# A change to a kernel

A Trainium2 kernel in Tile for eight cores. Each change is traced through the code before it is run; then its result is given, and at the end why.

## The inputs

From the reference program:

~~~python
D_MODEL = 1024
BATCH = 1
SEQ = 1024
DEPTH = 1
GRID_W = 64
CTX_LEN = 256
DA_HEADS = 4
DA_HEAD_DIM = 64
DA_V_DIM = 2 * DA_HEAD_DIM
DA_WIDTH = DA_HEADS * DA_V_DIM
HG_HEADS = 4
HG_HEAD_DIM = 128
HG_WIDTH = HG_HEADS * HG_HEAD_DIM
MIX_WIDTH = DA_WIDTH + HG_WIDTH
IN_WIDTH = 3 * DA_WIDTH + 5 * HG_WIDTH
SPLITS = (DA_WIDTH, 2 * DA_WIDTH, 3 * DA_WIDTH, 3 * DA_WIDTH + HG_WIDTH,
          3 * DA_WIDTH + 2 * HG_WIDTH, 3 * DA_WIDTH + 3 * HG_WIDTH, 3 * DA_WIDTH + 4 * HG_WIDTH)
CTX_KV_END = 3 * DA_WIDTH + 3 * HG_WIDTH
CTX_SPLITS = (DA_WIDTH, 2 * DA_WIDTH, 2 * DA_WIDTH + HG_WIDTH, 2 * DA_WIDTH + 2 * HG_WIDTH)
CHUNK = 64
Q_BLOCK = 128
N_EXPERTS = 16
CAPACITY_FACTOR = 2
EXPERT_FF = 1024
ROPE_THETA = 10000.0
NORM_EPS = 1e-6
kernel_name = "hybrid_diffattn_hgrn2_ecmoe_dit_layer"
_drawn_inputs = setup_float32
def setup_float32(seed: int = 0) -> dict:
    key = jax.random.key(0)
    ks = jax.random.split(key, 24)
    D = D_MODEL
    def nrm(k, shape, scale):
        return jax.random.normal(k, shape, jnp.float32) * scale
    return {
        "x": nrm(ks[0], (BATCH, SEQ, D), 1.0),
        "c": nrm(ks[1], (BATCH, D), 1.0),
        "ctx": nrm(ks[2], (BATCH, CTX_LEN, D), 1.0),
        "c_ctx": nrm(ks[3], (D,), 1.0),
        "w_ada": nrm(ks[4], (DEPTH, D, 6 * D), 0.5 * D ** -0.5),
        "b_ada": nrm(ks[5], (DEPTH, 6 * D), 0.02),
        "norm_pre_mix": 1.0 + nrm(ks[6], (DEPTH, D), 0.05),
        "norm_post_mix": 1.0 + nrm(ks[7], (DEPTH, D), 0.05),
        "norm_pre_ffn": 1.0 + nrm(ks[8], (DEPTH, D), 0.05),
        "norm_post_ffn": 1.0 + nrm(ks[9], (DEPTH, D), 0.05),
        "w_in": nrm(ks[10], (DEPTH, D, IN_WIDTH), D ** -0.5),
        "da_lambda_q1": nrm(ks[11], (DEPTH, DA_HEAD_DIM), 0.1),
        "da_lambda_k1": nrm(ks[12], (DEPTH, DA_HEAD_DIM), 0.1),
        "da_lambda_q2": nrm(ks[13], (DEPTH, DA_HEAD_DIM), 0.1),
        "da_lambda_k2": nrm(ks[14], (DEPTH, DA_HEAD_DIM), 0.1),
        "da_subln": 1.0 + nrm(ks[15], (DEPTH, DA_V_DIM), 0.05),
        "hg_lower_bound": nrm(ks[16], (DEPTH + 1, 2, HG_WIDTH), 0.5),
        "hg_norm": 1.0 + nrm(ks[17], (DEPTH, HG_HEAD_DIM), 0.05),
        "w_out": nrm(ks[18], (DEPTH, MIX_WIDTH, D), MIX_WIDTH ** -0.5),
        "w_router": nrm(ks[19], (DEPTH, D, N_EXPERTS), D ** -0.5),
        "w_gate": nrm(ks[20], (DEPTH, N_EXPERTS, D, EXPERT_FF), D ** -0.5),
        "w_up": nrm(ks[21], (DEPTH, N_EXPERTS, D, EXPERT_FF), D ** -0.5),
        "w_down": nrm(ks[22], (DEPTH, N_EXPERTS, EXPERT_FF, D), EXPERT_FF ** -0.5),
    }
def setup_float32(seed=0):
    import zlib
    import numpy as np
    out = dict(_drawn_inputs(seed))
    spreads = {}
    factors = {'norm_post_ffn': 3.816,
     'da_lambda_k1': 2.731,
     'da_lambda_q2': 3.598,
     'da_lambda_k2': 4.412,
     'da_subln': 2.896}
    for name, (base, spread) in spreads.items():
        noise = np.random.default_rng([zlib.crc32(name.encode()), seed]).standard_normal(out[name].shape)
        drawn = base * np.exp(spread * noise) if base else spread * noise
        out[name] = jnp.asarray(drawn.astype(out[name].dtype))
    for name, factor in factors.items():
        out[name] = (out[name] * factor).astype(out[name].dtype)
    return out
def setup_inputs():
    return {k: jnp.asarray(v).astype(jnp.bfloat16) for k, v in setup_float32(0).items()}
~~~

## The kernel

This version passes the check below. Parts that the changes do not touch are left out, as marked.

~~~python
import numpy as np
import ml_dtypes
from concourse import mybir
import concourse.bass as bass
from concourse.kernels.custom_comms.mesh import (
    tile_mesh_allgather_device,
    tile_mesh_alltoall_device,
)
dt = mybir.dt
Alu = mybir.AluOpType
AF = mybir.ActivationFunctionType
AX = mybir.AxisListType
F16, F32, BF = dt.float16, dt.float32, dt.bfloat16
RG = [list(range(8))]
EPS = 1e-6
def input_shard_spec():
    a = ("core_a", "core_b", "hbm")
    return {
        "w_gate": (None, a, None, None),
        "w_up": (None, a, None, None),
        "w_down": (None, a, None, None),
    }
def _tables():
# ... lines 24 to 35 left out
    ident = np.eye(128)
# ... lines 37 to 39 left out
    sgn2 = np.stack([np.tile(np.array([[v, 0.5 - 0.5 * v, 0.5 + 0.5 * v, 0.0]]), (128, 1)) for v in (1.0, -1.0)]).astype(np.float32)
    s, r = np.arange(128)[:, None], np.arange(128)[None]
    same = s // 32 == r // 32
    mask = np.stack([np.tile(same & (s <= r), (1, 4)), np.tile(same & (s >= r), (1, 4))]).astype(np.uint16)
    tri = (s <= r).astype(np.float64)
    iot = np.tile(np.arange(128)[None], (128, 1))
    c16 = np.concatenate([ident, perm, tri, iot], 1).astype(np.float16)
    return rope, ropeq, sgn2, mask, c16, ident.astype(np.float32), ident.astype(ml_dtypes.bfloat16)
def kernel(tc, ins, outs):
    nc = tc.nc
    V, A, G, T = nc.vector, nc.scalar, nc.gpsimd, nc.tensor
# ... lines 51 to 62 left out
    with ExitStack() as st:
        P = st.enter_context(tc.sbuf_pool(name="persist", bufs=1))
        W = st.enter_context(tc.sbuf_pool(name="wts", bufs=1, side="right"))
        PS = st.enter_context(tc.psum_pool(name="ps", bufs=2))
        def big(name, dtype=F32):
            n = 1536 if dtype == F32 else 3072
            return PS.tile([128, n], dtype, name=name, tag="big")
        def small(name, dtype=F32):
            n = 512 if dtype == F32 else 1024
            return PS.tile([128, n], dtype, name=name, tag="s")
        def after(d, ev):
            tc.add_manual_dep(
                d.ins, ev.ins.name, mybir.DependencyInfo(mybir.DependencyClass.Sync, mybir.DependencyReason.DATA), reason="order"
            )
        def rsqrt(out, ss, scale, tmp):
            A.activation(tmp, ss, AF.Ln, bias=eps[:, 0:1], scale=scale)
            A.activation(out, tmp, AF.Exp, scale=-0.5)
        c16 = P.tile([128, 512], F16, name="c16")
        id32 = P.tile([128, 128], F32, name="id32")
        idb = P.tile([128, 128], BF, name="idb")
        sgn = P.tile([128, 4], F32, name="sgn")
        eps = P.tile([128, 1], F32, name="eps")
        ones16 = P.tile([128, 128], BF, name="ones16")
        rows = P.tile([84, 128], BF, name="rows")
        cols = P.tile([128, 84], F32, name="cols")
        ident, perm, tri, iot = (c16[:, i * 128 : (i + 1) * 128] for i in range(4))
# ... lines 89 to 91 left out
        zer = P.tile([128, 512], F16, name="zer")
        V.memset(zer[:], 0.0)
        one16 = P.tile([128, 128], F16, name="one16")
# ... lines 95 to 97 left out
        A0 = phI.enter_context(tc.sbuf_pool(name="pI", bufs=1, side="right"))
        phX = ExitStack()
        X0 = phX.enter_context(tc.sbuf_pool(name="pX", bufs=1))
        cin = X0.tile([128, 2], BF, name="cin")
        nc.scalar.dma_start(out=cin[:, 0:1], in_=ins["c"][0, bass.ds(pid * 128, 128)].unsqueeze(1))
        nc.scalar.dma_start(out=cin[:, 1:2], in_=ins["c_ctx"][bass.ds(pid * 128, 128)].unsqueeze(1))
        xown = P.tile([128, 1024], BF, name="xown")
        nc.sync.dma_start(out=xown[:], in_=ins["x"][0, bass.ds(pid * 128, 128), :])
        xcown = X0.tile([32, 1024], BF, name="xcown")
        nc.sync.dma_start(out=xcown[:], in_=ins["ctx"][0, bass.ds(pid * 32, 32), :])
        nc.sync.dma_start(out=c16[:], in_=c16_d[:, :])
        wa = X0.tile([128, 2048], BF, name="wa")
# ... lines 110 to 118 left out
        lamr = A0.tile([128, 4, 64], BF, name="lamr")
        for i, n in enumerate(("da_lambda_q1", "da_lambda_k1", "da_lambda_q2", "da_lambda_k2")):
            nc.gpsimd.dma_start(out=lamr[:, i, :], in_=ins[n][0:1, :].to_broadcast([128, 64]))
        junk = P.tile([128, 1024], BF, name="junk")
        wv = ins["w_in"][0].rearrange("(k p) x -> p k x", p=128)
        win = {}
        late = []
        def winload(n, off):
            win[n] = A0.tile([128, 8, 128], BF, name="w_" + n)
            return nc.sync.dma_start(out=win[n][:], in_=wv[:, :, bass.ds(off, 128)])
# ... lines 129 to 134 left out
        wr = P.tile([128, 8, 16], BF, name="wr")
        nc.sync.dma_start(out=wr[:], in_=ins["w_router"][0].rearrange("(k p) x -> p k x", p=128))
        def sigmoid_chain(dst, src, scale=-1.0):
            A.activation(dst, src, AF.Exp, scale=scale)
            V.tensor_scalar(out=dst, in0=dst, scalar1=1e18, scalar2=None, op0=Alu.min)
            A.activation(dst, dst, AF.Ln, bias=1.0)
            A.activation(dst, dst, AF.Exp, scale=-1.0)
        csg = X0.tile([128, 2], F32, name="csg")
        cs16 = A0.tile([128, 2], F16, name="cs16")
        sigmoid_chain(csg[:], cin[:])
        V.tensor_tensor(out=cs16[:], in0=csg[:], in1=cin[:], op=Alu.mult)
        ssx = P.tile([128, 2], F32, name="ssx")
        rx = P.tile([128, 2], F32, name="rx")
        rt = P.tile([128, 2], F32, name="rt")
        xro = X0.tile([128, 1024], F16, name="xro")
        xco = X0.tile([32, 1024], F16, name="xco")
        V.memset(ssx[:], 1.0)
        A.activation(junk[:], xown[:], AF.Square, accum_out=ssx[:, 0:1])
        j2 = X0.tile([32, 1024], BF, name="junk2")
# ... lines 154 to 157 left out
        V.tensor_scalar(out=xro[:], in0=xown[:], scalar1=rx[:, 0:1], scalar2=None, op0=Alu.mult)
        V.tensor_scalar(out=xco[:], in0=xcown[:], scalar1=rx[0:32, 1:2], scalar2=None, op0=Alu.mult)
        mine32 = [X0.tile([128, 320 + 32 * (1 - h)], F32, name=f"mine{h}") for h in range(2)]
        mine = [m_[:, 0:320].bitcast(F16) for m_ in mine32]
        recv32 = [X0.tile([128, 8, 320 + 32 * (1 - h)], F32, name=f"recv{h}") for h in range(2)]
        recv = [m_[:, :, 0:320].bitcast(F16) for m_ in recv32]
        def ag_x(h, stream):
            tile_mesh_allgather_device(tc, recv32[h][:], mine32[h][:], "R p f -> S p R f", replica_groups=RG, stream=stream)
        for h in range(2):
# ... lines 167 to 183 left out
        V.tensor_copy(out=cols[:], in_=pc[:, 0:84])
# ... lines 185 to 188 left out
        b1 = P.tile([128, 8], F32, name="b1")
        V.tensor_scalar(out=b1[:], in0=cols[:, 40:48], scalar1=1.0, scalar2=None, op0=Alu.add)
        mA = P.tile([128, 16, 2], F32, name="mA")
        gs1 = P.tile([128, 2, 8], F32, name="gs1")
        sh1 = P.tile([128, 2, 8], F32, name="sh1")
        V.tensor_reduce(out=mA[:].rearrange("p a b -> p (a b)"), in_=recv32[0][:, :, 320:352].rearrange("p r x -> p x r"), axis=AX.X, op=Alu.add)
        bcc = lambda a: a.unsqueeze(1).to_broadcast([128, 2, 8])
        V.tensor_tensor(out=gs1[:], in0=mA[:, 8:16, :].rearrange("p k c -> p c k"), in1=bcc(b1[:]), op=Alu.add)
        V.tensor_tensor(out=gs1[:], in0=gs1[:], in1=bcc(cols[:, 0:8]), op=Alu.mult)
        V.tensor_tensor(out=sh1[:], in0=mA[:, 0:8, :].rearrange("p k c -> p c k"), in1=bcc(cols[:, 32:40]), op=Alu.add)
        hT = A0.tile([128, 8, 1280], F16, name="hT")
# ... lines 200 to 214 left out
        hTo = P.tile([128, 8, 128], F16, name="hTo")
# ... lines 216 to 220 left out
        wvi = A0.tile([128, 8, 256], BF, name="wvi")
        late.append(nc.sync.dma_start(out=wvi[:, :, 0:128], in_=wv[:, :, bass.ds(hd * 128 + 1024, 128)]))
        late.append(nc.sync.dma_start(out=wvi[:, :, 128:256], in_=wv[:, :, bass.ds(hd * 128 + 2560, 128)]))
        rope = A0.tile([128, 2, 1024], F16, name="rope")
        late.append(nc.sync.dma_start(out=rope[:], in_=rope_d[:, :, :]))
        ropeq = A0.tile([128, 2, 512], F16, name="ropeq")
        late.append(nc.sync.dma_start(out=ropeq[:], in_=ropeq_d.rearrange("d p c t -> p d c t")[:, bass.ds(dr, 1)].rearrange("p d c t -> p (d c) t")))
        late.append(winload("hq", hd * 128 + 3072))
        wa2 = W.tile([128, 8192], BF, name="wa2", tag="w_gate0")
        late.append(nc.sync.dma_start(out=wa2[:, 0:4096], in_=ins["w_ada"][0, bass.ds(pid * 128, 128), 2048:6144]))
        wg_in = wa2[:, 4096:8192].rearrange("p (k x) -> p k x", k=8)
        late.append(nc.sync.dma_start(out=wg_in, in_=wv[:, :, 3584:4096]))
        def wload(pool, n, e_, tag=None):
            w_ = pool.tile([128, 8, 1024], BF, name=f"{n}{e_}", tag=tag or f"{n}{e_}")
            src = ins["w_out"][0] if n == "w_out" else ins[n][0, e_]
            src = src.rearrange("(k p) f -> p k f", p=128)
            for q_ in range(2):
                i_ = nc.sync.dma_start(out=w_[:, 4 * q_ : 4 * q_ + 4], in_=src[:, 4 * q_ : 4 * q_ + 4])
                late.append(i_)
            return w_
        wo = wload(W, "w_out", 0)
# ... lines 242 to 244 left out
        SEG = ((0, 512), (512, 512), (1024, 256))
        H0 = phA.enter_context(tc.sbuf_pool(name="pH", bufs=1, reuse_waits="tile"))
        def mm(ps, w, lo, n, ks=range(8)):
            for k in ks:
                for o in range(0, n, 512):
                    w_ = min(512, n - o)
                    T.matmul(ps[:, o : o + w_], lhsT=w[:, k, :], rhs=hT[:, k, lo + o : lo + o + w_], start=(k == 0), stop=(k == 7))
        msk = H0.tile([128, 512], dt.uint16, name="msk")
        nc.gpsimd.dma_start(out=msk[:], in_=mask_d.rearrange("d p f -> p d f")[:, bass.ds(dr, 1), :].rearrange("p d f -> p (d f)"))
        zps, kps = big("zps"), big("kps")
        for ks in (range(4), range(4, 8)):
            mm(zps, win["f"], 0, 1280, ks)
            mm(kps, win["k"], 0, 1280, ks)
        lbc = P.tile([128, 3], F32, name="lbc")
        V.tensor_tensor(out=lbc[:, 0:1], in0=cols[:, 83:84], in1=cols[:, 82:83], op=Alu.subtract)
        A.activation(lbc[:, 0:1], lbc[:, 0:1], AF.Exp)
        V.tensor_scalar(out=lbc[:, 0:1], in0=lbc[:, 0:1], scalar1=1e18, scalar2=1.0, op0=Alu.min, op1=Alu.add)
        V.reciprocal(out=lbc[:, 0:1], in_=lbc[:, 0:1])
        V.tensor_scalar(out=lbc[:, 1:2], in0=lbc[:, 0:1], scalar1=-1.0, scalar2=1.0, op0=Alu.mult, op1=Alu.add)
        V.tensor_scalar(out=lbc[:, 2:3], in0=lbc[:, 0:1], scalar1=1.0, scalar2=-1.0, op0=Alu.mult, op1=Alu.add)
        e = H0.tile([128, 1284], F32, name="e", tag="f32", bufs=3)[:, 0:1280]
        sigmoid_chain(e[:], zps[:, 0:1280])
        kT = H0.tile([128, 1280], F16, name="kT")
        kraw = H0.tile([128, 1024], F16, name="kraw", tag="kq")
        A.activation(kraw[:], kps[:, 256:1280], AF.Copy)
        V.tensor_copy(out=kT[:, 0:256], in_=kps[:, 0:256])
        lf = H0.tile([128, 1284], F32, name="lf", tag="f32", bufs=3)[:, 0:1280]
        A.activation(lf[:], e[:], AF.Ln, bias=lbc[:, 0:1], scale=lbc[:, 1:2])
        kk = H0.tile([128, 1280], F16, name="kk")
        lfs = H0.tile([128, 1284], F32, name="lfs", tag="f32", bufs=3)
        V.memset(lfs[:, 0:2], 0.0)
        V.memset(lfs[:, 1282:1284], 0.0)
        V.tensor_scalar(out=lfs[:, 2:1282], in0=lf[:], scalar1=-5.4, scalar2=sgn[:, 0:1], op0=Alu.max, op1=Alu.mult)
        zero = P.tile([128, 1], F32, name="zero")
        V.memset(zero[:], 0.0)
        E = H0.tile([128, 1282], F32, name="E")
        V.tensor_tensor_scan(out=E[:], data0=lfs[:, bass.ds(1 - dr, 1282)], data1=zero[:, 0:1].to_broadcast([128, 1282]), initial=0.0, op0=Alu.add, op1=Alu.add)
# ... lines 282 to 284 left out
        for k in range(8):
            T.matmul(qps[:, 0:512], lhsT=win["q"][:, k, :], rhs=hTq[:, k, :, bass.ds(dr * 64, 64)], start=(k == 0), stop=(k == 7))
        qraw = H0.tile([128, 512], F16, name="qraw", tag="qo")
        A.activation(qraw[:], qps[:, 0:512], AF.Copy)
        def rope_apply(dst, raw, cs, sn):
            pr = small("pr")
            T.matmul(pr[:], lhsT=perm, rhs=raw, start=True, stop=True)
            t1 = H0.tile([128, 512], F16, name="rt1", tag="rt1", bufs=2)
            t2 = H0.tile([128, 512], F16, name="rt2", tag="rt2", bufs=2)
            V.tensor_tensor(out=t1[:], in0=pr[:], in1=sn, op=Alu.mult)
            G.tensor_tensor(out=t2[:], in0=raw, in1=cs, op=Alu.mult)
            V.tensor_tensor(out=dst, in0=t1[:], in1=t2[:], op=Alu.add)
        qT = H0.tile([128, 512], F16, name="qT")
        rope_apply(qT[:], qraw[:], ropeq[:, 0], ropeq[:, 1])
        for i in range(2):
            rope_apply(kT[:, 256 + 512 * i : 768 + 512 * i], kraw[:, 512 * i : 512 * i + 512], rope[:, 0, 512 * i : 512 * i + 512], rope[:, 1, 512 * i : 512 * i + 512])
        vi = H0.tile([128, 10, 256], F16, name="vi")
        for g5 in range(2):
            pv = big("pv")
            for i in range(5):
                for k in range(8):
                    tt = g5 * 5 + i
                    T.matmul(pv[:, i * 256 : i * 256 + 256], lhsT=hT[:, k, tt * 128 : tt * 128 + 128], rhs=wvi[:, k, :], start=(k == 0), stop=(k == 7))
            A.activation(vi[:, g5 * 5 : g5 * 5 + 5, :].rearrange("p a b -> p (a b)"), pv[:, 0:1280], AF.Copy)
        sg = P.tile([128, 512], F16, name="sg")
        pg = small("pg")
# ... lines 311 to 313 left out
        pgs = H0.tile([128, 512], F32, name="pgs")
        A.activation(pgs[:], pg[:], AF.Copy)
        r3 = lambda a: a.rearrange("p (n c) -> p n c", c=32)
        El = r3(E[:, 257:1281])
        prv = H0.tile([128, 32], F32, name="prv")
        end = H0.tile([128, 32], F32, name="end")
        ectx = H0.tile([128, 1], F32, name="ectx")
        gch = H0.tile([128, 32], F32, name="gch")
        kw = H0.tile([128, 1280], F16, name="kw")
        V.tensor_copy(out=prv[:], in_=E[:, bass.ds(dr * 33 + 256, 993)][:, 0:993:32])
        V.tensor_copy(out=end[:], in_=E[:, bass.ds(288 - dr * 31, 993)][:, 0:993:32])
        V.tensor_copy(out=ectx[:], in_=E[:, bass.ds(256 - dr * 255, 1)])
        x32 = H0.tile([128, 1284], F32, name="x32", tag="f32", bufs=3)[:, 0:1024]
        xw = H0.tile([128, 1280], F16, name="xw", tag="xw", bufs=2)
        A.activation(xw[:, 0:256], E[:, 1:257], AF.Exp, bias=ectx[:, 0:1], scale=-1.0)
        V.tensor_tensor(out=r3(x32[:]), in0=end[:].unsqueeze(2).to_broadcast([128, 32, 32]), in1=El, op=Alu.subtract)
        A.activation(xw[:, 256:1280], x32[:], AF.Exp)
        V.tensor_tensor(out=kw[:], in0=kk[:], in1=xw[:], op=Alu.mult)
        V.tensor_tensor(out=gch[:], in0=end[:], in1=prv[:], op=Alu.subtract)
        A.activation(gch[:], gch[:], AF.Exp)
        gct = H0.tile([128, 32], F32, name="gct")
        V.tensor_scalar(out=gct[:], in0=gch[:, ::-1], scalar1=sgn[:, 1:2], scalar2=None, op0=Alu.mult)
        V.scalar_tensor_tensor(out=gct[:], in0=gch[:], scalar=sgn[:, 2:3], in1=gct[:], op0=Alu.mult, op1=Alu.add)
        kTok = H0.tile([128, 10, 128], F16, name="kTok")
        for g in range(2):
            pk = small("pk", F16)
            for i in range(5):
                T.transpose(pk[:, i * 128 : i * 128 + 128], kw[:, (g * 5 + i) * 128 : (g * 5 + i) * 128 + 128], ident)
            V.tensor_copy(out=kTok[:, g * 5 : g * 5 + 5, :].rearrange("p a b -> p (a b)"), in_=pk[:, 0:640])
        Sall = H0.tile([128, 32, 128], F16, name="Sall")
        ps0 = small("ps0")
        for i in range(2):
            T.matmul(ps0[:, 0:128], lhsT=kTok[:, i, :], rhs=vi[:, i, 128:256], start=(i == 0), stop=(i == 1))
        V.tensor_copy(out=Sall[:, bass.ds(31 * dr, 1), :].rearrange("p a b -> p (a b)"), in_=ps0[:, 0:128])
        pdS = H0.tile([128, 8, 4, 128], F16, name="pdS")
        for g in range(2):
            pdb = big("pdb")
            pds = small("pds")
            for j in range(4):
                for i in range(4):
                    r0, tt = 32 * j, 2 + g * 4 + i
                    o_ = pdb[:, j * 512 + i * 128 : j * 512 + i * 128 + 128] if j < 3 else pds[:, i * 128 : i * 128 + 128]
                    T.matmul(o_, lhsT=kTok[r0 : r0 + 32, tt, :], rhs=vi[r0 : r0 + 32, tt, 128:256], start=True, stop=True, tile_position=(r0, 0))
            big_o, big_i = pdS[:, g * 4 : g * 4 + 4, 0:3, :].rearrange("p a j b -> p j a b"), pdb[:].rearrange("p (j a b) -> p j a b", j=3, b=128)
            sm_o, sm_i = pdS[:, g * 4 : g * 4 + 4, 3, :], pds[:].rearrange("p (a b) -> p a b", b=128)
            if g == 0:
                A.activation(big_o, big_i, AF.Copy)
                V.tensor_copy(out=sm_o, in_=sm_i)
            else:
                V.tensor_copy(out=big_o, in_=big_i)
                A.activation(sm_o, sm_i, AF.Copy)
        hq = H0.tile([128, 1024], F16, name="hq")
        for g in range(2):
            hqps = small("hqps")
            mm(hqps, win["hq"], 256 + 512 * g, 512)
            A.activation(hq[:, g * 512 : g * 512 + 512], hqps[:], AF.Copy)
        pm2 = small("pm2")
        for ch in range(16, 48):
            T.matmul(pm2[:, ch - 16 : ch - 15], lhsT=wa2[:, (ch - 16) * 128 : (ch - 15) * 128], rhs=cs16[:, 0:1], start=True, stop=True)
        modB = A0.tile([128, 32], F32, name="modB")
        modBall = A0.tile([128, 8, 32], F32, name="modBall")
        V.tensor_copy(out=modB[:], in_=pm2[:, 0:32])
        tile_mesh_allgather_device(tc, modBall[:], modB[:], "R p f -> S p R f", replica_groups=RG)
        mB = P.tile([128, 32], F32, name="mB")
        V.tensor_reduce(out=mB[:], in_=modBall[:].rearrange("p r x -> p x r"), axis=AX.X, op=Alu.add)
        V.tensor_tensor(out=mB[:], in0=mB[:], in1=cols[:, 48:80], op=Alu.add)
        with tc.issue_after(last_h.ins):
            lam = P.tile([128, 4], F32, name="lam")
            lt = P.tile([128, 2, 64], F32, name="lt")
            V.tensor_tensor(out=lt[:], in0=lamr[:, 0:4:2, :], in1=lamr[:, 1:4:2, :], op=Alu.mult)
            V.tensor_reduce(out=lam[:, 0:2], in_=lt[:], axis=AX.X, op=Alu.add)
            A.activation(lam[:, 0:2], lam[:, 0:2], AF.Exp)
            V.tensor_tensor(out=lam[:, 2:3], in0=lam[:, 1:2], in1=lam[:, 0:1], op=Alu.subtract)
            V.tensor_scalar(out=lam[:, 2:3], in0=lam[:, 2:3], scalar1=-0.2, scalar2=None, op0=Alu.add)
            sub8 = P.tile([128, 1], F32, name="sub8")
            V.tensor_scalar(out=sub8[:], in0=cols[:, 80:81], scalar1=0.8, scalar2=None, op0=Alu.mult)
        phI.close()
        W2 = st.enter_context(tc.sbuf_pool(name="wts2", bufs=1, side="right", reuse_waits="tile"))
        wt = {("w_up", 0): wload(W2, "w_up", 0)}
        wt[("w_down", 0)] = wload(W2, "w_down", 0)
        sda = P.tile([128, 8, 64], F16, name="sda")
        rda = P.tile([128, 8, 64], F16, name="rda")
        def attend(i):
            dg = []
            Ps = []
            for sub in range(2):
                sps = big("sps")
                r0 = 64 * sub
                for lo, n in SEG:
                    T.matmul(sps[:, lo : lo + n], lhsT=qT[r0 : r0 + 64, i * 128 : i * 128 + 128], rhs=kT[r0 : r0 + 64, lo : lo + n], start=True, stop=True)
                for _ in range(3):
                    T.matmul(sps[:, 1280:1536], lhsT=ident, rhs=kT[:, 0:256], start=True, stop=True)
                mx = H0.tile([128, 1], F32, name="mx", tag="mx", bufs=3)
                V.tensor_reduce(out=mx[:], in_=sps[:, 0:1280], axis=AX.X, op=Alu.max)
                nm = H0.tile([128, 1], F32, name="nm", tag="nm", bufs=3)
                V.tensor_scalar(out=nm[:], in0=mx[:], scalar1=-0.125, scalar2=None, op0=Alu.mult)
                p16 = H0.tile([128, 1280], F16, name="p16", tag="p16", bufs=4)
                sm = H0.tile([128, 1], F32, name="sm", tag="sm", bufs=4)
                A.activation(p16[:], sps[:, 0:1280], AF.Exp, bias=nm[:, 0:1], scale=0.125, accum_out=sm[:])
                V.reciprocal(out=sm[:], in_=sm[:])
                if sub == 1:
                    V.tensor_tensor(out=sm[:], in0=sm[:], in1=lam[:, 2:3], op=Alu.mult)
                d_ = H0.tile([128, 128], F16, name="dg", tag="dg", bufs=4)
                V.tensor_scalar(out=d_[:], in0=ident, scalar1=sm[:, 0:1], scalar2=None, op0=Alu.mult)
                dg.append(d_)
                Ps.append(p16)
            aT = H0.tile([128, 1280], F16, name="aT", tag="aT", bufs=2)
            for lo, n in SEG:
                aps = small("aps")
                for o in range(0, n, 128):
                    for sub in range(2):
                        T.matmul(aps[:, o : o + 128], lhsT=Ps[sub][:, lo + o : lo + o + 128], rhs=dg[sub][:], start=(sub == 0), stop=(sub == 1))
                if lo == 512:
                    V.tensor_copy(out=aT[:, lo : lo + n], in_=aps[:, 0:n])
                else:
                    A.activation(aT[:, lo : lo + n], aps[:, 0:n], AF.Copy)
            po = small("po")
            for kt in range(10):
                T.matmul(po[:, 0:128], lhsT=vi[:, kt, 0:128], rhs=aT[:, kt * 128 : kt * 128 + 128], start=(kt == 0), stop=(kt == 9))
            A.activation(oda[:, i * 128 : i * 128 + 128], po[:, 0:128], AF.Copy)
        oda = H0.tile([128, 512], F16, name="oda", tag="qo")
        def attend_end():
            osq_ = H0.tile([128, 512], BF, name="osq_")
            A.activation(osq_[:], oda[:], AF.Square)
            pn = small("pn")
            T.matmul(pn[:], lhsT=ones16[:], rhs=osq_[:], start=True, stop=True)
            rn = H0.tile([128, 512], F32, name="rn")
            rsqrt(rn[:], pn[:], 1.0 / 128, rn[:])
            V.scalar_tensor_tensor(out=sda[:].rearrange("p a b -> p (a b)"), in0=oda[:], scalar=sub8[:, 0:1], in1=rn[:], op0=Alu.mult, op1=Alu.mult)
            tile_mesh_alltoall_device(tc, rda[:], sda[:], replica_groups=RG)
        pdf = pdS[:].rearrange("p a b c -> p (a b) c")
        nslot = [m + dr * (31 - 2 * m) for m in range(32)]
        at = lambda t_, m: t_[:, bass.ds(nslot[m], 1), :].rearrange("p a b -> p (a b)")
        for m in range(31):
            V.scalar_tensor_tensor(out=at(Sall, m + 1), in0=at(Sall, m), scalar=gct[:, m : m + 1], in1=at(pdf, m), op0=Alu.mult, op1=Alu.add)
        qx = H0.tile([128, 1024], F16, name="qx", tag="kq")
        x32b = H0.tile([128, 1284], F32, name="x32", tag="f32", bufs=3)[:, 0:1024]
        G.tensor_tensor(out=r3(x32b[:]), in0=El, in1=prv[:].unsqueeze(2).to_broadcast([128, 32, 32]), op=Alu.subtract)
        xq = H0.tile([128, 1280], F16, name="xw", tag="xw", bufs=2)
        A.activation(xq[:, 0:1024], x32b[:], AF.Exp)
        G.tensor_tensor(out=qx[:], in0=hq[:], in1=xq[:, 0:1024], op=Alu.mult)
        x32c = H0.tile([128, 1284], F32, name="x32", tag="f32", bufs=3)[:, 0:1024]
        G.tensor_tensor(out=r3(x32c[:]), in0=El, in1=El[:, :, 16:17].to_broadcast([128, 32, 32]), op=Alu.subtract)
        ep = H0.tile([128, 1024], BF, name="ep")
        en = H0.tile([128, 1024], BF, name="en")
        ep32 = H0.tile([128, 1284], F32, name="ep32", tag="f32", bufs=3)[:, 0:1024]
        A.activation(ep32[:], x32c[:], AF.Exp)
        G.tensor_tensor(out=ep[:], in0=hq[:], in1=ep32[:], op=Alu.mult)
        en32 = H0.tile([128, 1284], F32, name="en32", tag="f32", bufs=3)[:, 0:1024]
        A.activation(en32[:], x32c[:], AF.Exp, scale=-1.0)
        G.tensor_tensor(out=en[:], in0=kk[:, 256:1280], in1=en32[:], op=Alu.mult)
        attend(0)
        attend(1)
        sgt = H0.tile([128, 512], F32, name="sgt")
        sigmoid_chain(sgt[:], pgs[:])
        V.scalar_tensor_tensor(out=sg[:], in0=sgt[:], scalar=cols[:, 81:82], in1=pgs[:], op0=Alu.mult, op1=Alu.mult)
        wt[("w_gate", 0)] = wload(W, "w_gate", 0)
        vec = P.tile([128, 4, 8], F32, name="vec")
        G.tensor_tensor(out=vec[:, 0], in0=mB[:, 0:8], in1=cols[:, 8:16], op=Alu.mult)
        G.tensor_scalar(out=vec[:, 1], in0=mB[:, 16:24], scalar1=1.0, scalar2=None, op0=Alu.add)
        G.tensor_tensor(out=vec[:, 1], in0=vec[:, 1], in1=cols[:, 16:24], op=Alu.mult)
        G.tensor_copy(out=vec[:, 2], in_=mB[:, 8:16])
        G.tensor_tensor(out=vec[:, 3], in0=mB[:, 24:32], in1=cols[:, 24:32], op=Alu.mult)
        bc = [P.tile([128, 1024], F32 if i == 0 else F16, name=f"bc{i}") for i in range(4)]
        pvr = small("pvr")
        T.transpose(pvr[0:32, 0:128], vec[:].rearrange("p a b -> p (a b)"), id32[:])
        vr32 = H0.tile([32, 128], F32, name="vr32")
        vr16 = H0.tile([32, 128], F16, name="vr16")
        V.tensor_copy(out=vr32[:], in_=pvr[0:32, 0:128])
        V.tensor_copy(out=vr16[:], in_=pvr[0:32, 0:128])
        DP = st.enter_context(tc.tile_pool(name="rows_d", bufs=1, space=bass.MemoryType.DRAM))
        d32 = DP.tile([8, 128], F32, name="d32")
        d16 = DP.tile([32, 128], F16, name="d16")
        nc.gpsimd.dma_start(out=d32[:, :], in_=vr32[0:8, :])
        nc.gpsimd.dma_start(out=d16[:, :], in_=vr16[:, :])
        for i in range(4):
            src = d32[:, :] if i == 0 else d16[8 * i : 8 * i + 8, :]
            nc.sync.dma_start(out=bc[i][:], in_=src.rearrange("a b -> (a b)").unsqueeze(0).to_broadcast([128, 1024]))
        wr32 = H0.tile([128, 8, 16], F32, name="wr32")
        G.tensor_copy(out=wr32[:], in_=wr[:])
        wr1 = H0.tile([128, 8, 16], F32, name="wr1")
        wrx = H0.tile([128, 8, 16], F32, name="wrx")
        wr3 = H0.tile([128, 8, 3, 16], BF, name="wr3")
        G.tensor_tensor(out=wr1[:], in0=wr32[:], in1=vec[:, 1].unsqueeze(2).to_broadcast([128, 8, 16]), op=Alu.mult)
        wr2 = P.tile([128, 8, 16], F32, name="wr2")
        G.tensor_tensor(out=wr2[:], in0=wr1[:], in1=vec[:, 0].unsqueeze(2).to_broadcast([128, 8, 16]), op=Alu.mult)
        wsh = H0.tile([128, 8, 16], F32, name="wsh")
        G.tensor_tensor(out=wsh[:], in0=wr32[:], in1=vec[:, 2].unsqueeze(2).to_broadcast([128, 8, 16]), op=Alu.mult)
        wsr = H0.tile([128, 16], F32, name="wsr")
        V.tensor_reduce(out=wsr[:], in_=wsh[:].rearrange("p k x -> p x k"), axis=AX.X, op=Alu.add)
        one32 = H0.tile([128, 128], F32, name="one32")
        G.memset(one32[:], 1.0)
# ... lines 506 to 510 left out
        scT = H0.tile([128, 1024], F16, name="scT")
        G.memset(scT[:], 0.0)
        for g in range(2):
            pq = small("pq")
            for i in range(4):
                b = (g * 4 + i) * 128
                T.matmul(pq[:, i * 128 : i * 128 + 128], lhsT=en[:, b : b + 128], rhs=ep[:, b : b + 128], start=True, stop=True)
            V.copy_predicated(out=scT[:, g * 512 : g * 512 + 512], mask=msk[:], data=pq[:])
        attend(2)
        xoT = H0.tile([128, 1024], BF, name="xoT", tag="xoT")
        pxo = small("pxo", BF)
        for k in range(8):
            T.transpose(pxo[:, k * 128 : k * 128 + 128], xown[:, k * 128 : k * 128 + 128], idb[:])
        A.activation(xoT[:], pxo[:], AF.Copy)
        plg = small("plg")
        for k in range(8):
            T.matmul(plg[:, 0:48], lhsT=xoT[:, k * 128 : k * 128 + 128], rhs=wr3[:, k].rearrange("p a b -> p (a b)"), start=(k == 0), stop=(k == 7))
        T.matmul(plg[:, 64:80], lhsT=one32[:], rhs=wsr[:], start=True, stop=True)
        lgab = P.tile([128, 32], F32, name="lgab")
        V.tensor_reduce(out=lgab[:, 0:16], in_=plg[:, 0:48].rearrange("p (a b) -> p b a", a=3), axis=AX.X, op=Alu.add)
        V.tensor_copy(out=lgab[:, 16:32], in_=plg[:, 64:80])
        attend(3)
        attend_end()
        shg = P.tile([128, 8, 128], F16, name="shg")
        rhg = P.tile([128, 8, 128], F16, name="rhg")
        for g in range(2):
            pO = small("pO")
            for i in range(4):
                blk = g * 4 + i
                T.matmul(pO[:, i * 128 : i * 128 + 128], lhsT=vi[:, 2 + blk, 128:256], rhs=scT[:, blk * 128 : blk * 128 + 128], start=True, stop=False)
                for j in range(4):
                    c_ = i * 128 + j * 32
                    T.matmul(pO[:, c_ : c_ + 32], lhsT=Sall[:, blk * 4 + j, :], rhs=qx[:, blk * 128 + j * 32 : blk * 128 + j * 32 + 32], start=False, stop=(j == 3))
            (V.tensor_copy if g else (lambda out, in_: A.activation(out, in_, AF.Copy)))(out=shg[:, g * 4 : g * 4 + 4].rearrange("p a b -> p (a b)"), in_=pO[:])
        tile_mesh_alltoall_device(tc, rhg[:], shg[:], replica_groups=RG, stream=1)
        phA.close()
        Q0 = st.enter_context(tc.sbuf_pool(name="pB", bufs=1, reuse_waits="tile"))
        wts = lambda e_: [wt[(n, e_)] for n in ("w_gate", "w_up", "w_down")]
        inp = lambda k: rda[:, 2 * k : 2 * k + 2, :].rearrange("p a b -> p (a b)") if k < 4 else yin[:, (k - 4) * 128 : (k - 3) * 128]
        osum = Q0.tile([128, 512], F32, name="osum")
        yin = Q0.tile([128, 512], F16, name="yin")
        osq = Q0.tile([128, 512], BF, name="osq")
        rr = Q0.tile([128, 512], F32, name="rr", tag="t4", bufs=3)
        yps = big("yps")
        yT = big("yT")
        def ytok(ks):
            for k in ks:
                for g in range(2):
                    T.matmul(yps[:, g * 512 : g * 512 + 512], lhsT=inp(k), rhs=wo[:, k, g * 512 : g * 512 + 512], start=(k == 0), stop=(k == 7))
        def ychan(ks):
            for k in ks:
                for d in range(8):
                    T.matmul(yT[:, d * 128 : d * 128 + 128], lhsT=wo[:, k, d * 128 : d * 128 + 128], rhs=inp(k), start=False, stop=(k == 7 and d % 4 == 3))
        for g in range(2):
            T.matmul(yT[:, g * 512 : g * 512 + 512], lhsT=ident, rhs=zer[:], start=True, stop=False)
        wps = small("wps")
        for i in range(5):
            T.matmul(wps[:], lhsT=ident, rhs=shg[:, 0:4].rearrange("p a b -> p (a b)"), start=True, stop=True)
        ev = V.tensor_tensor(
            out=osum[:].rearrange("p (a b) -> p a b", a=4), in0=rhg[:, 0:8:2, :], in1=rhg[:, 1:8:2, :], op=Alu.add
        )
        A.activation(osq[:], osum[:], AF.Square)
        V.tensor_tensor(out=osum[:], in0=osum[:], in1=sg[:], op=Alu.mult)
        ytok(range(4))
        pss = small("pss")
        T.matmul(pss[:], lhsT=ones16[:], rhs=osq[:], start=True, stop=True)
        ychan(range(4))
        rsqrt(rr[:], pss[:], 1.0 / 128, rr[:])
        V.tensor_tensor(out=yin[:], in0=rr[:], in1=osum[:], op=Alu.mult)
# ... lines 580 to 585 left out
        st2 = Q0.tile([128, 8], F32, name="st2")
        yT32 = Q0.tile([128, 1024], F32, name="yT32", tag="t4", bufs=3)
        yb = Q0.tile([128, 1024], F32, name="yb", tag="t4", bufs=3)
        for g in range(2):
            c_, d_ = slice(g * 512, g * 512 + 512), slice(512 - g * 512, 1024 - g * 512)
            A.activation(junk[:, c_], yps[:, c_], AF.Square, accum_out=st2[:, g : g + 1])
            V.tensor_tensor(out=yb[:, d_], in0=yps[:, d_], in1=bc[0][:, d_], op=Alu.mult)
        V.tensor_tensor(out=st2[:, 0:1], in0=st2[:, 0:1], in1=st2[:, 1:2], op=Alu.add)
        rsqrt(st2[:, 1:2], st2[:, 0:1], 1.0 / 1024, st2[:, 2:3])
        x1 = Q0.tile([128, 1024], F32, name="x1")
        A.activation(yT32[:, 0:512], yT[:, 0:512], AF.Copy)
        A.activation(yT32[:, 512:1024], yT[:, 512:1024], AF.Copy)
        for g in range(2):
            c_ = slice(g * 512, g * 512 + 512)
            V.scalar_tensor_tensor(out=x1[:, c_], in0=yb[:, c_], scalar=st2[:, 1:2], in1=xown[:, c_], op0=Alu.mult, op1=Alu.add)
            A.activation(junk[:, c_], x1[:, c_], AF.Square, accum_out=st2[:, 3 + g : 4 + g])
        V.tensor_tensor(out=st2[:, 3:4], in0=st2[:, 3:4], in1=st2[:, 4:5], op=Alu.add)
        rsqrt(st2[:, 5:6], st2[:, 3:4], 1.0 / 1024, st2[:, 6:7])
# ... lines 604 to 606 left out
        lg = Q0.tile([128, 16], F32, name="lg")
        V.scalar_tensor_tensor(out=lg[:], in0=ply[:, 0:16], scalar=st2[:, 1:2], in1=lgab[:, 0:16], op0=Alu.mult, op1=Alu.add)
        V.scalar_tensor_tensor(out=lg[:], in0=lg[:], scalar=st2[:, 5:6], in1=lgab[:, 16:32], op0=Alu.mult, op1=Alu.add)
        sm2 = Q0.tile([128, 4], F32, name="sm2")
        V.tensor_reduce(out=sm2[:, 0:1], in_=lg[:], axis=AX.X, op=Alu.max, negate=True)
        aff = Q0.tile([128, 16], F32, name="aff")
# ... lines 613 to 615 left out
        V.reciprocal(out=sm2[:, 2:3], in_=sm2[:, 1:2])
        aff_i = V.tensor_scalar(out=aff[:], in0=aff[:], scalar1=sm2[:, 2:3], scalar2=None, op0=Alu.mult)
        afm = Q0.tile([128, 8, 2], F32, name="afm")
        h2f = Q0.tile([128, 1024], F16, name="h2f", tag="t4", bufs=3)
        h2 = Q0.tile([128, 1024], BF, name="h2")
        h2a = Q0.tile([128, 8, 1024], BF, name="h2a")
# ... lines 622 to 626 left out
        NV = 5
        rk = Q0.tile([128, 8, 2], F32, name="rk")
        mk = Q0.tile([128, 8, 2], F16, name="mk")
        naf = Q0.tile([128, 8, 2], F32, name="naf")
        V.tensor_scalar(out=naf[:], in0=afm[:], scalar1=-(1.0 + 2.0**-23), scalar2=-1e-37, op0=Alu.mult, op1=Alu.add)
        for e_ in range(2):
            abc = Q0.tile([128, 1024], F32, name="abc", tag="t4", bufs=3)
# ... lines 634 to 642 left out
            for t_ in range(8):
                G_ = Q0.tile([128, NV * 128], BF, name="G_", tag="G_", bufs=12)
# ... lines 645 to 667 left out
        sl = Q0.tile([128, 8, 2], F32, name="sl")
        V.tensor_tensor(out=sl[:].rearrange("p a b -> p (a b)"), in0=pp[:, 0:16], in1=mk[:].rearrange("p a b -> p (a b)"), op=Alu.mult)
        V.tensor_scalar(out=sl[:], in0=sl[:], scalar1=-1.0, scalar2=None, op0=Alu.add)
        oh = Q0.tile([128, 8, 2, 128], BF, name="oh")
# ... lines 672 to 674 left out
        xinT = Q0.tile([128, 8, 256], BF, name="xinT")
# ... lines 676 to 685 left out
        hid = [Q0.tile([128, 1024], BF, name=f"hid{e_}") for e_ in range(2)]
        hidT = [Q0.tile([128, 8, 128], BF, name=f"hidT{e_}") for e_ in range(2)]
        owT = Q0.tile([128, 2, 1024], BF, name="owT")
        afb = Q0.tile([128, 8, 2], BF, name="afb")
        asl = Q0.tile([128, 2], F32, name="asl")
        yo = [Q0.tile([128, 1024], BF, name=f"yo{e_}") for e_ in range(2)]
        fs = [W.tile([128, 8, 512], BF, name="fs0", tag="w_gate0"), Q0.tile([128, 8, 512], BF, name="fs1", tag="w_gate1")]
        fr = [W2.tile([128, 8, 512], BF, name="fr0", tag="w_up0"), Q0.tile([128, 8, 512], BF, name="fr1", tag="w_up1")]
        def gate_up(e_, g):
            wg, wu, _ = wts(e_)
            pG = big("pG")
            for k in range(8):
                for w_, o in ((wg, 0), (wu, 512)):
                    T.matmul(pG[:, o : o + 512], lhsT=xinT[:, k, e_ * 128 : e_ * 128 + 128], rhs=w_[:, k, g * 512 : g * 512 + 512], start=(k == 0), stop=(k == 7))
            sgm = Q0.tile([128, 512], BF, name="sgm", tag="sgm", bufs=2)
            i_ = A.activation(sgm[:], pG[:, 0:512], AF.Silu)
            V.tensor_tensor(out=hid[e_][:, g * 512 : g * 512 + 512], in0=sgm[:], in1=pG[:, 512:1024], op=Alu.mult)
            return i_
        def turn(e_):
            ph = small("ph", BF)
            for k in range(8):
                T.transpose(ph[:, k * 128 : k * 128 + 128], hid[e_][:, k * 128 : k * 128 + 128], idb[:])
            V.tensor_copy(out=hidT[e_][:].rearrange("p a b -> p (a b)"), in_=ph[:])
        def scat_w(e_):
            pw = small("pw", BF)
            for t_ in range(8):
                T.transpose(pw[:, t_ * 128 : t_ * 128 + 128], oh[:, t_, e_], idb[:])
            A.activation(owT[:, e_], pw[:], AF.Copy)
        def down(py, e_, g):
            wd = wts(e_)[2]
            for k in range(8):
                T.matmul(py[:, e_ * 512 : e_ * 512 + 512], lhsT=hidT[e_][:, k, :], rhs=wd[:, k, g * 512 : g * 512 + 512], start=(k == 0), stop=(k == 7))
            o_ = yo[e_][:, g * 512 : g * 512 + 512]
            if e_:
                V.tensor_scalar(out=o_, in0=py[:, 512:1024], scalar1=asl[:, 1:2], scalar2=None, op0=Alu.mult)
            else:
                A.activation(o_, py[:, 0:512], AF.Copy, scale=asl[:, 0:1])
        def scatter(g):
            for t_ in range(8):
                pf_ = small("pf_")
                for e_ in range(2):
                    T.matmul(pf_[:], lhsT=owT[:, e_, t_ * 128 : t_ * 128 + 128], rhs=yo[e_][:, g * 512 : g * 512 + 512], start=(e_ == 0), stop=(e_ == 1))
                if t_ % 2:
                    V.tensor_copy(out=fs[g][:, t_], in_=pf_[:])
                else:
                    A.activation(fs[g][:, t_], pf_[:], AF.Copy)
            tile_mesh_alltoall_device(tc, fr[g][:], fs[g][:], replica_groups=RG, stream=2 + g)
# ... lines 733 to 736 left out
        V.tensor_copy(out=afb[:], in_=afm[:])
# ... lines 738 to 741 left out
        V.tensor_copy(out=asl[:], in_=pa[:, 0:2])
# ... lines 743 to 747 left out
        py = [big("py0"), None]
# ... lines 749 to 751 left out
        py[1] = big("py1")
# ... lines 753 to 756 left out
        st3 = Q0.tile([128, 6], F32, name="st3")
# ... lines 758 to 762 left out
        V.tensor_tensor(out=st3[:, 2:3], in0=st3[:, 0:1], in1=st3[:, 1:2], op=Alu.add)
        rsqrt(st3[:, 3:4], st3[:, 2:3], 1.0 / 1024, st3[:, 4:5])
        of = Q0.tile([128, 1024], BF, name="of")
        for g in range(2):
            c_ = slice(g * 512, g * 512 + 512)
            fo = Q0.tile([128, 512], F32, name="fo", tag="t4", bufs=3)
            V.scalar_tensor_tensor(out=fo[:], in0=pz[:, c_], scalar=st3[:, 3:4], in1=bc[3][:, c_], op0=Alu.mult, op1=Alu.mult)
            V.tensor_tensor(out=of[:, c_], in0=fo[:], in1=x1[:, c_], op=Alu.add)
            oa = (Q0, W)[g].tile([128, 8, 512], BF, name=f"oa{g}", tag=("h2a", "w_out0")[g])
# ... lines 772 to 774 left out
~~~

## The check

Each version is built for the chip and then run in the instruction-level simulator with its race detector on. The run must end, and the outputs must be finite and agree with the reference within bounds. A version can fail by a data race, a semaphore race, a deadlock, NaN or inf, wrong values, a read of memory that it has not written, or a refusal by the build. The simulator fills memory that was never written with NaN and refuses most reads of bytes that still belong to an earlier tile. Tile gives a tile its slot at its first write; tiles of one tag take their slots in the order in which the code first writes them, while other ready work may be reordered; a deadlock over slots is found when the kernel is built.

## Change 1, to the kernel above

~~~diff
--- before.py
+++ after.py
@@ -298,6 +298,16 @@
         rope_apply(qT[:], qraw[:], ropeq[:, 0], ropeq[:, 1])
         for i in range(2):
             rope_apply(kT[:, 256 + 512 * i : 768 + 512 * i], kraw[:, 512 * i : 512 * i + 512], rope[:, 0, 512 * i : 512 * i + 512], rope[:, 1, 512 * i : 512 * i + 512])
+        pm2 = small("pm2")
+        for ch in range(16, 48):
+            T.matmul(pm2[:, ch - 16 : ch - 15], lhsT=wa2[:, (ch - 16) * 128 : (ch - 15) * 128], rhs=cs16[:, 0:1], start=True, stop=True)
+        modB = A0.tile([128, 32], F32, name="modB")
+        modBall = A0.tile([128, 8, 32], F32, name="modBall")
+        V.tensor_copy(out=modB[:], in_=pm2[:, 0:32])
+        tile_mesh_allgather_device(tc, modBall[:], modB[:], "R p f -> S p R f", replica_groups=RG)
+        mB = P.tile([128, 32], F32, name="mB")
+        V.tensor_reduce(out=mB[:], in_=modBall[:].rearrange("p r x -> p x r"), axis=AX.X, op=Alu.add)
+        V.tensor_tensor(out=mB[:], in0=mB[:], in1=cols[:, 48:80], op=Alu.add)
         vi = H0.tile([128, 10, 256], F16, name="vi")
         for g5 in range(2):
             pv = big("pv")
@@ -363,20 +373,6 @@
                 V.tensor_copy(out=big_o, in_=big_i)
                 A.activation(sm_o, sm_i, AF.Copy)
         hq = H0.tile([128, 1024], F16, name="hq")
-        for g in range(2):
-            hqps = small("hqps")
-            mm(hqps, win["hq"], 256 + 512 * g, 512)
-            A.activation(hq[:, g * 512 : g * 512 + 512], hqps[:], AF.Copy)
-        pm2 = small("pm2")
-        for ch in range(16, 48):
-            T.matmul(pm2[:, ch - 16 : ch - 15], lhsT=wa2[:, (ch - 16) * 128 : (ch - 15) * 128], rhs=cs16[:, 0:1], start=True, stop=True)
-        modB = A0.tile([128, 32], F32, name="modB")
-        modBall = A0.tile([128, 8, 32], F32, name="modBall")
-        V.tensor_copy(out=modB[:], in_=pm2[:, 0:32])
-        tile_mesh_allgather_device(tc, modBall[:], modB[:], "R p f -> S p R f", replica_groups=RG)
-        mB = P.tile([128, 32], F32, name="mB")
-        V.tensor_reduce(out=mB[:], in_=modBall[:].rearrange("p r x -> p x r"), axis=AX.X, op=Alu.add)
-        V.tensor_tensor(out=mB[:], in0=mB[:], in1=cols[:, 48:80], op=Alu.add)
         with tc.issue_after(last_h.ins):
             lam = P.tile([128, 4], F32, name="lam")
             lt = P.tile([128, 2, 64], F32, name="lt")
@@ -393,44 +389,52 @@
         wt[("w_down", 0)] = wload(W2, "w_down", 0)
         sda = P.tile([128, 8, 64], F16, name="sda")
         rda = P.tile([128, 8, 64], F16, name="rda")
-        def attend(i):
-            dg = []
-            Ps = []
-            for sub in range(2):
-                sps = big("sps")
-                r0 = 64 * sub
-                for lo, n in SEG:
-                    T.matmul(sps[:, lo : lo + n], lhsT=qT[r0 : r0 + 64, i * 128 : i * 128 + 128], rhs=kT[r0 : r0 + 64, lo : lo + n], start=True, stop=True)
-                for _ in range(3):
-                    T.matmul(sps[:, 1280:1536], lhsT=ident, rhs=kT[:, 0:256], start=True, stop=True)
-                mx = H0.tile([128, 1], F32, name="mx", tag="mx", bufs=3)
-                V.tensor_reduce(out=mx[:], in_=sps[:, 0:1280], axis=AX.X, op=Alu.max)
-                nm = H0.tile([128, 1], F32, name="nm", tag="nm", bufs=3)
-                V.tensor_scalar(out=nm[:], in0=mx[:], scalar1=-0.125, scalar2=None, op0=Alu.mult)
-                p16 = H0.tile([128, 1280], F16, name="p16", tag="p16", bufs=4)
-                sm = H0.tile([128, 1], F32, name="sm", tag="sm", bufs=4)
-                A.activation(p16[:], sps[:, 0:1280], AF.Exp, bias=nm[:, 0:1], scale=0.125, accum_out=sm[:])
-                V.reciprocal(out=sm[:], in_=sm[:])
-                if sub == 1:
-                    V.tensor_tensor(out=sm[:], in0=sm[:], in1=lam[:, 2:3], op=Alu.mult)
-                d_ = H0.tile([128, 128], F16, name="dg", tag="dg", bufs=4)
-                V.tensor_scalar(out=d_[:], in0=ident, scalar1=sm[:, 0:1], scalar2=None, op0=Alu.mult)
-                dg.append(d_)
-                Ps.append(p16)
-            aT = H0.tile([128, 1280], F16, name="aT", tag="aT", bufs=2)
+        aS, aM, aP, aG, aT = {}, {}, {}, {}, {}
+        def S(i, sub):
+            sps = aS[i, sub] = big("sps")
+            r0 = 64 * sub
             for lo, n in SEG:
-                aps = small("aps")
-                for o in range(0, n, 128):
-                    for sub in range(2):
-                        T.matmul(aps[:, o : o + 128], lhsT=Ps[sub][:, lo + o : lo + o + 128], rhs=dg[sub][:], start=(sub == 0), stop=(sub == 1))
-                if lo == 512:
-                    V.tensor_copy(out=aT[:, lo : lo + n], in_=aps[:, 0:n])
-                else:
-                    A.activation(aT[:, lo : lo + n], aps[:, 0:n], AF.Copy)
+                T.matmul(sps[:, lo : lo + n], lhsT=qT[r0 : r0 + 64, i * 128 : i * 128 + 128], rhs=kT[r0 : r0 + 64, lo : lo + n], start=True, stop=True)
+            for _ in range(3):
+                T.matmul(sps[:, 1280:1536], lhsT=ident, rhs=kT[:, 0:256], start=True, stop=True)
+        def MX(i, sub):
+            mx = H0.tile([128, 1], F32, name="mx", tag="mx", bufs=3)
+            V.tensor_reduce(out=mx[:], in_=aS[i, sub][:, 0:1280], axis=AX.X, op=Alu.max)
+            nm = aM[i, sub] = H0.tile([128, 1], F32, name="nm", tag="nm", bufs=3)
+            V.tensor_scalar(out=nm[:], in0=mx[:], scalar1=-0.125, scalar2=None, op0=Alu.mult)
+        def EX(i, sub):
+            p16 = H0.tile([128, 1280], F16, name="p16", tag="p16", bufs=4)
+            sm = H0.tile([128, 1], F32, name="sm", tag="sm", bufs=4)
+            aP[i, sub] = p16, sm
+            A.activation(p16[:], aS[i, sub][:, 0:1280], AF.Exp, bias=aM[i, sub][:, 0:1], scale=0.125, accum_out=sm[:])
+        def SM(i, sub):
+            sm = aP[i, sub][1]
+            V.reciprocal(out=sm[:], in_=sm[:])
+            if sub == 1:
+                V.tensor_tensor(out=sm[:], in0=sm[:], in1=lam[:, 2:3], op=Alu.mult)
+            d_ = aG[i, sub] = H0.tile([128, 128], F16, name="dg", tag="dg", bufs=4)
+            V.tensor_scalar(out=d_[:], in0=ident, scalar1=sm[:, 0:1], scalar2=None, op0=Alu.mult)
+        def AP(i, seg):
+            if seg == 0:
+                aT[i] = H0.tile([128, 1280], F16, name="aT", tag="aT", bufs=2)
+            lo, n = SEG[seg]
+            aps = small("aps")
+            for o in range(0, n, 128):
+                for sub in range(2):
+                    T.matmul(aps[:, o : o + 128], lhsT=aP[i, sub][0][:, lo + o : lo + o + 128], rhs=aG[i, sub][:], start=(sub == 0), stop=(sub == 1))
+            if seg == 1:
+                V.tensor_copy(out=aT[i][:, lo : lo + n], in_=aps[:, 0:n])
+            else:
+                A.activation(aT[i][:, lo : lo + n], aps[:, 0:n], AF.Copy)
+        def AV(i):
             po = small("po")
             for kt in range(10):
-                T.matmul(po[:, 0:128], lhsT=vi[:, kt, 0:128], rhs=aT[:, kt * 128 : kt * 128 + 128], start=(kt == 0), stop=(kt == 9))
+                T.matmul(po[:, 0:128], lhsT=vi[:, kt, 0:128], rhs=aT[i][:, kt * 128 : kt * 128 + 128], start=(kt == 0), stop=(kt == 9))
             A.activation(oda[:, i * 128 : i * 128 + 128], po[:, 0:128], AF.Copy)
+        def HQ(g):
+            hqps = small("hqps")
+            mm(hqps, win["hq"], 256 + 512 * g, 512)
+            A.activation(hq[:, g * 512 : g * 512 + 512], hqps[:], AF.Copy)
         oda = H0.tile([128, 512], F16, name="oda", tag="qo")
         def attend_end():
             osq_ = H0.tile([128, 512], BF, name="osq_")
@@ -444,8 +448,48 @@
         pdf = pdS[:].rearrange("p a b c -> p (a b) c")
         nslot = [m + dr * (31 - 2 * m) for m in range(32)]
         at = lambda t_, m: t_[:, bass.ds(nslot[m], 1), :].rearrange("p a b -> p (a b)")
-        for m in range(31):
-            V.scalar_tensor_tensor(out=at(Sall, m + 1), in0=at(Sall, m), scalar=gct[:, m : m + 1], in1=at(pdf, m), op0=Alu.mult, op1=Alu.add)
+        ch_m = iter(range(31))
+        def CH(n=1):
+            for m in [m_ for m_, _ in zip(ch_m, range(n))]:
+                V.scalar_tensor_tensor(out=at(Sall, m + 1), in0=at(Sall, m), scalar=gct[:, m : m + 1], in1=at(pdf, m), op0=Alu.mult, op1=Alu.add)
+        with tc.manual_schedule(engines={mybir.EngineType.PE, mybir.EngineType.Activation, mybir.EngineType.DVE}):
+            S(0, 0)
+            S(0, 1)
+            MX(0, 0)
+            CH()
+            EX(0, 0)
+            HQ(0)
+            MX(0, 1)
+            CH()
+            EX(0, 1)
+            HQ(1)
+            for i in range(4):
+                nx = i < 3
+                if nx:
+                    S(i + 1, 0)
+                SM(i, 0)
+                CH()
+                if nx:
+                    S(i + 1, 1)
+                    MX(i + 1, 0)
+                    CH()
+                SM(i, 1)
+                CH()
+                if nx:
+                    EX(i + 1, 0)
+                AP(i, 0)
+                AP(i, 1)
+                CH()
+                if nx:
+                    MX(i + 1, 1)
+                    CH()
+                AP(i, 2)
+                if nx:
+                    EX(i + 1, 1)
+                    CH()
+                AV(i)
+                CH()
+            CH(31)
         qx = H0.tile([128, 1024], F16, name="qx", tag="kq")
         x32b = H0.tile([128, 1284], F32, name="x32", tag="f32", bufs=3)[:, 0:1024]
         G.tensor_tensor(out=r3(x32b[:]), in0=El, in1=prv[:].unsqueeze(2).to_broadcast([128, 32, 32]), op=Alu.subtract)
@@ -462,8 +506,6 @@
         en32 = H0.tile([128, 1284], F32, name="en32", tag="f32", bufs=3)[:, 0:1024]
         A.activation(en32[:], x32c[:], AF.Exp, scale=-1.0)
         G.tensor_tensor(out=en[:], in0=kk[:, 256:1280], in1=en32[:], op=Alu.mult)
-        attend(0)
-        attend(1)
         sgt = H0.tile([128, 512], F32, name="sgt")
         sigmoid_chain(sgt[:], pgs[:])
         V.scalar_tensor_tensor(out=sg[:], in0=sgt[:], scalar=cols[:, 81:82], in1=pgs[:], op0=Alu.mult, op1=Alu.mult)
@@ -516,7 +558,6 @@
                 b = (g * 4 + i) * 128
                 T.matmul(pq[:, i * 128 : i * 128 + 128], lhsT=en[:, b : b + 128], rhs=ep[:, b : b + 128], start=True, stop=True)
             V.copy_predicated(out=scT[:, g * 512 : g * 512 + 512], mask=msk[:], data=pq[:])
-        attend(2)
         xoT = H0.tile([128, 1024], BF, name="xoT", tag="xoT")
         pxo = small("pxo", BF)
         for k in range(8):
@@ -529,7 +570,6 @@
         lgab = P.tile([128, 32], F32, name="lgab")
         V.tensor_reduce(out=lgab[:, 0:16], in_=plg[:, 0:48].rearrange("p (a b) -> p b a", a=3), axis=AX.X, op=Alu.add)
         V.tensor_copy(out=lgab[:, 16:32], in_=plg[:, 64:80])
-        attend(3)
         attend_end()
         shg = P.tile([128, 8, 128], F16, name="shg")
         rhg = P.tile([128, 8, 128], F16, name="rhg")
~~~

### Trace

1. Hunks in order.
 - Hunk 1 adds `pm2`, `modB`, `modBall`, the allgather and `mB` after the `rope_apply` calls. It touches PSUM tag "s", the A0 tiles, `wa2`, `cs16` and the default collective stream.
 - Hunk 2 removes that block, and the two `hqps` trips, from before `phI.close()`.
 - Hunk 3 splits `attend` into `S`, `MX`, `EX`, `SM`, `AP`, `AV` and adds `HQ`. It touches PSUM tags "big" and "s" and H0 tags mx, nm, p16, sm, dg, aT.
 - Hunk 4 turns the 31-step chain into `CH` and adds a `tc.manual_schedule` block over PE, Activation and DVE.
 - Hunks 5 to 7 drop the four `attend` calls.

2. Hunk 1, sources. `pm2` reads `wa2[:, (ch - 16) * 128 : ...]`. At ch=16 that is columns 0:128, at ch=30 columns 1792:1920, at ch=47 columns 3968:4096. The DMA into `wa2[:, 0:4096]` precedes it in the code. `cs16` is written by `V.tensor_tensor(out=cs16[:], ...)`, and `cols` by the copy from `pc`. Output columns run 0 to 31, exactly what `modB` copies. Every source is written under its own name.

3. Hunk 1, resources. Each `pm2` matmul has start and stop set and its own column, so a later clear of written-bits, which the Trainium skill's PSUM page says affects bits and not data, costs nothing. `modB` and `modBall` remain A0 tiles used before the close. The default-stream order is still this allgather, then the `rda` all-to-all. `mB` is still written before `vec` reads it. This hunk closes.

4. Does the manual order lock PSUM tag "big" (two slots)? `S(0,0)` takes one slot and `S(0,1)` the other. `S(1,0)` needs `EX(0,0)` and the maximum from `MX(0,0)`; both precede it in the code. `S(1,1)` needs `EX(0,1)`, which stands before the loop. For i=1, `S(2,0)` needs `EX(1,0)`, issued in trip i=0, and `S(2,1)` needs `EX(1,1)`, also in trip 0. For i=3 `nx` is false and nothing new is taken. Every awaited reader stands earlier on its engine.

5. Tag "s", two slots. `HQ(0)` and `HQ(1)` take two. `AP(0,0)` waits for the first `hq` copy, which sits on Activation between `EX(0,0)` and `EX(0,1)`. `AP(0,1)` waits for the second. `AP(0,2)` waits for the `aps` copy of segment 0, on Activation after `EX(1,0)`. That exponential needs `S(1,0)` and `MX(1,0)`, both earlier. `AV(0)` waits for the DVE copy of segment 1. No ring forms.

6. H0 rings. p16 has four slots: (0,0), (0,1), (1,0), (1,1). `EX(2,0)` reuses (0,0), whose last reader is `AP(0,2)` in trip 0; `EX(2,0)` is in trip 1. `EX(3,1)` in trip 2 reuses (1,1), finished in trip 1. sm and dg follow the same four-step pattern. nm has three slots: nm(1,1) reuses nm(0,0), read by `EX(0,0)` before the loop. aT has two: aT[2] reuses aT[0], read by `AV(0)`. Closed.

7. The chain. `CH` draws from one iterator, so m runs 0, 1, 2 and onward without a repeat, and `CH(31)` takes the remainder. Before the loop two steps run. A trip with `nx` runs SM0, MX0, SM1, AP1, MX1, EX1 and AV, seven steps, so three trips give 21; the last trip gives four. That is 27, leaving four for `CH(31)`. In `zip(ch_m, range(n))` the iterator comes first, so a value is drawn and lost when `range(n)` ends. With n=1, zip draws m=0, pairs it with 0, then draws m=1 and finds the range exhausted.

8. Step 7 must be corrected: that discarded draw matters. Each `CH()` therefore applies one m and consumes two. First call: m=0 applied, m=1 lost. Second: m=2 applied, m=3 lost. So `at(Sall, 2)` is never written by m=1, and m=2 reads `in0=at(Sall, 2)`. By the sixteenth call m=30 is drawn and applied; later calls get nothing, and `CH(31)` gets nothing.

9. Who else writes `Sall` slot 2? The only writers printed are the `ps0` copy, at `bass.ds(31 * dr, 1)`, which is slot m=0, and this chain, which writes slot m+1. With `nslot[m] = m + dr * (31 - 2 * m)`, dr=0 places m=2 at slot 2 and dr=1 at slot 29. The applied steps are m=0, 2, 4, ..., 30, skipping 31 as out of range, so logical slots 1, 3, 5, ... are written. Step m=30 is the last value of `range(31)` and writes logical 31. Logical slots 2, 4, ..., 30 hold nothing.

10. First reader of the gap: `in0=at(Sall, m)` at m=2, the second `CH()`, on DVE right after `MX(0, 1)`. `Sall` is an H0 tile with no memset printed, so those bytes were never written under this name. The simulator holds NaN there or refuses the read as another tile's bytes. The `pO` matmuls also read `Sall[:, blk * 4 + j, :]` for all 32 slots. This is certain on every schedule and every core.

11. Second place: `HQ(g)` reads `win["hq"]` and `hT`, both A0 tiles, and A0 was entered in `phI`. The printed order is `phI.close()`, then `W2` on the same right side, then `wload(W2, "w_up", 0)`, and only then `HQ(0)`. The removed trips stood before the close. If the `w_up` or `w_down` weights land over `hT`, the projection reads another tile's bytes. Whether a release waits for such a late reader, or the build objects, is unprinted. It is a possible exposure, with possible refusal or a cycle.

12. Remaining places. `oda`, `sub8` and `lam` are written before use. `attend_end` still follows all four query blocks. DVE operands of `CH` start at partition 0 in SBUF, so they remain legal.

13. Weighing. Rings and PSUM slots close. Two faults stand: `HQ` after its source pool has closed, and the skipped chain steps. The chain fault makes a read of bytes that are unwritten or owned by another tile, and it is certain. NaN is the alternative outcome if the unwritten slots are accepted by the read check, and a build refusal or lock is the alternative for `HQ`. The forecast is a read of memory not written or not owned.

Verdict before the run: it reads memory that it has not written, or goes out of bounds (chance of passing: 3 in 100).

### Result

The version read memory that it had not written, or went out of bounds.

~~~text
concourse.bass_interp.WorkerFailure: Worker process crashed during simulation: 1 (exit code 1), 3 (exit code 1), 4 (exit code 1), 7 (exit code 1)
Worker 1 raised RuntimeError: Attempt to read data for sbuf tensor Sall_627 (id: 83) accessed memory that's uninitialized
(The other workers' errors are in this exception's `raised`, and on stderr.)
~~~

## Trying a fix

Steps 7 to 10 name it: `zip(ch_m, range(n))` discards every second m, so m=2 reads the unwritten slot of `Sall_627`, worker 1's uninitialized tensor. Putting `range(n)` first discards nothing. Step 11's late `HQ` reads are mended by closing `phI` after them.

~~~diff
--- before.py
+++ after.py
@@ -384,8 +384,4 @@
             sub8 = P.tile([128, 1], F32, name="sub8")
             V.tensor_scalar(out=sub8[:], in0=cols[:, 80:81], scalar1=0.8, scalar2=None, op0=Alu.mult)
-        phI.close()
-        W2 = st.enter_context(tc.sbuf_pool(name="wts2", bufs=1, side="right", reuse_waits="tile"))
-        wt = {("w_up", 0): wload(W2, "w_up", 0)}
-        wt[("w_down", 0)] = wload(W2, "w_down", 0)
         sda = P.tile([128, 8, 64], F16, name="sda")
         rda = P.tile([128, 8, 64], F16, name="rda")
@@ -451,5 +447,5 @@
         ch_m = iter(range(31))
         def CH(n=1):
-            for m in [m_ for m_, _ in zip(ch_m, range(n))]:
+            for m in [m_ for _, m_ in zip(range(n), ch_m)]:
                 V.scalar_tensor_tensor(out=at(Sall, m + 1), in0=at(Sall, m), scalar=gct[:, m : m + 1], in1=at(pdf, m), op0=Alu.mult, op1=Alu.add)
         with tc.manual_schedule(engines={mybir.EngineType.PE, mybir.EngineType.Activation, mybir.EngineType.DVE}):
@@ -491,4 +487,8 @@
                 CH()
             CH(31)
+        phI.close()
+        W2 = st.enter_context(tc.sbuf_pool(name="wts2", bufs=1, side="right", reuse_waits="tile"))
+        wt = {("w_up", 0): wload(W2, "w_up", 0)}
+        wt[("w_down", 0)] = wload(W2, "w_down", 0)
         qx = H0.tile([128, 1024], F16, name="qx", tag="kq")
         x32b = H0.tile([128, 1284], F32, name="x32", tag="f32", bufs=3)[:, 0:1024]
~~~

With `range(n)` first, 27 calls of `CH()` apply m=0 to 26 and `CH(31)` applies 27 to 30, so all 32 slots of `Sall` are filled. `hT` and `win["hq"]` stay open for `HQ`, and `W2` still follows `A0` on the right side. No pool opens between the old and new place of the close, and `A0` and `H0` overlapped before, so space should hold. A cycle in the fixed engine order is the remaining risk. Chance of passing: 80 in 100.

The patched version passed the check.

The run confirms that the version with both mends passes under this check; it was not run on a chip. Putting `range(n)` first cures the skipped steps. Moving `phI.close()` with the `W2` loads was not tested alone, so neither a fault in step 11's reads nor a need for the move is proven, and "are mended" says too much. The move gives up the earlier place of the `w_up` and `w_down` loads in the code. The interleaved order stays whole.

## Why change 1 failed

The rule is Python's: `zip` draws from its arguments from left to right and stops at the first that is exhausted, so a shared iterator placed first loses a value at the end of each call, as long as it still holds one when the later argument runs out. Before the change, the plain `for m in range(31)` protected these lines.

A chip would be harmed as well (not run): the code leaves 15 of 32 states unwritten, so stale bytes would enter both the chain and the `pO` matmuls.

The trace in hindsight. Step 8 decided it, by running `zip` with `n=1` and counting one applied and two consumed; steps 9 and 10 took that to the unwritten slots. Step 7's "m runs 0, 1, 2 and onward", "`CH(31)` takes the remainder" and "leaving four for `CH(31)`" are false for this version: sixteen calls exhaust the iterator and `CH(31)` gets none. Step 8 corrected it. Step 7's 27 calls recount correctly.

Step 13's "Two faults stand" goes beyond the evidence: the runs bear out one. The failing version reached simulation with `HQ` after `phI.close()`, so the build refusal and the build-time lock named for `HQ` did not occur. The patched version moved the close together with the other mend. Step 10's "every core" follows from the code, but the message names only workers 1, 3, 4 and 7.

To carry over. When a loop is cut into pieces fed from one shared iterator, run the helper twice by hand: a `zip` with the shared iterator first discards one value per call while that iterator still has values left.
